# A change to a kernel

A Trainium2 kernel in raw Bass. Each change is traced through the code before it is run; then its result is given, and at the end why.

## The inputs

From the reference program:

~~~python
D_MODEL = 1024
BATCH = 1
SEQ = 256
DEPTH = 2
N_META = 16
D_ATTN = 512
D_REC = 512
D_MIX = D_ATTN + D_REC
ATTN_HEADS = 4
ATTN_HEAD_DIM = 64
V_HEAD_DIM = 2 * ATTN_HEAD_DIM
ROPE_DIM = ATTN_HEAD_DIM // 4
ROPE_THETA = 500000.0
REC_BLOCKS = 8
REC_BLOCK_DIM = D_REC // REC_BLOCKS
CONV_WIDTH = 4
LRU_C = 8.0
D_FF = -(-8 * D_MODEL // (3 * 256)) * 256
Q_BLOCK = 128
EPS = 1e-6
N_IN = 3 * D_ATTN + 2 * D_REC
GRID_W = 64
CTX_LEN = 256
NEG_INF = -1e30
MIX_WIDTH = D_MODEL
A_GROUPS = 4
A_CHUNK = 128
A_WIDTH = MIX_WIDTH // 2
A_GDIM = A_WIDTH // A_GROUPS
B_HEADS = 8
B_WIDTH = MIX_WIDTH - A_WIDTH
B_HDIM = B_WIDTH // B_HEADS
NA_ROWS = 8
NA_COLS = 16
NA_QCB = NA_COLS
NA_KCB = 2 * NA_COLS
C_HEADS = 16
C_KV_HEADS = 4
C_HDIM = D_MODEL // C_HEADS
C_QBLOCK = 128
ROPE_THETA_2 = 10000.0
D_FF_2 = 2816
CONV_W = 3
N_EVEN = (DEPTH + 1) // 2
N_ODD = DEPTH // 2
IN_AB = 2 * A_WIDTH + 3 * B_WIDTH
IN_C = (C_HEADS + 2 * C_KV_HEADS) * C_HDIM
_drawn_inputs = setup_inputs
def setup_inputs(seed=0):
    out = dict(first_inputs(seed))
    for name, value in second_inputs(seed + 1).items():
        if name != "x":
            out[name + "_2"] = value
    return out
def setup_inputs(seed=0):
    import zlib
    import numpy as np
    out = dict(_drawn_inputs(seed))
    spreads = {}
    factors = {'q_norm_g': 5.636,
     'k_norm_g': 4.985,
     'lambda_q2': 4.035,
     'subln_g': 3.866,
     'b_rg': 8.0,
     'b_ig': 8.0,
     'rec_norm_g': 3.589,
     'norm_ffn_g': 3.559,
     'a_b_s_2': 46.448,
     'a_v_g_2': 64.0,
     'b_rpb_2': 64.0,
     'c_q_g_2': 64.0,
     'c_k_g_2': 64.0,
     'conv_b_2': 52.867,
     'ctx_2': 3.201,
     'c_ctx_2': 3.305,
     'b_ada_2': 8.0,
     'norm_g_2': 6.278}
    for name, (base, spread) in spreads.items():
        noise = np.random.default_rng([zlib.crc32(name.encode()), seed]).standard_normal(out[name].shape)
        drawn = base * np.exp(spread * noise) if base else spread * noise
        out[name] = __import__('jax').numpy.asarray(drawn.astype(out[name].dtype))
    for name, factor in factors.items():
        out[name] = (out[name] * factor).astype(out[name].dtype)
    return out
~~~

## The kernel

This version passes the check below. Parts that the changes do not touch are left out, as marked.

~~~python
import math
from contextlib import ExitStack
import numpy as np
import concourse.bass as bass
from concourse import mybir
F32 = mybir.dt.float32
F32R = mybir.dt.float32r
ACT = mybir.ActivationFunctionType
ALU = mybir.AluOpType
AX_X = mybir.AxisListType.X
P = 128
D = 1024
KD = D // P
META = 16
SEQ = 256
CTX = 256
T1 = META + SEQ
T2 = SEQ + CTX
FF = 2816
FT = FF // P
FH = FT // 2
EPS = 1e-6
UNITS, UNIT = 4, KD * P
RAW = 4
CH = 2048
# ... lines 26 to 48 left out
    cols = (t % 64).astype(np.float32)[:, None] * inv
# ... lines 50 to 54 left out
    ident = np.eye(P, dtype=np.float32)
    ones = np.ones((P, P), np.float32)
    bones = np.kron(np.eye(2, dtype=np.float32), np.ones((64, 64), np.float32))
    spread = np.zeros((P, P), np.float32)
# ... lines 59 to 92 left out
LAM_COLS = 2 * 4 * 64
def program(nc, hT, ctxT, params, lamv, wgate, wsb, rpb, c_both, c_first, c_second,
            w_in1, w_out1, w_gu1, w_dn1, w_ada, w_in2, w_out2, w_qkv, w_outc, w_up2, w_dn2, out):
    ctx = ExitStack()
    with ctx:
        def sb(name, cols, dt=F32):
            return ctx.enter_context(nc.sbuf_tensor(name, [P, cols], dt))
        sems = {}
        def S(name):
            if name not in sems:
                sems[name] = ctx.enter_context(nc.semaphore(name))
            return sems[name]
        TH = T1 + CTX
# ... lines 106 to 108 left out
        raw = sb("raw", RAW * CH)
# ... lines 110 to 125 stand in the diff
        AH_t = sb("AH_t", FH * 512, F32R)
        AL_t = sb("AL_t", FH * 512, F32R)
        PA = ctx.enter_context(nc.psum_tensor("PA", [P, 4, 512], F32))
        PB = ctx.enter_context(nc.psum_tensor("PB", [P, 4, 512], F32))
        def tiles(t, start, n, width):
            return t[:, start:start + n * width].rearrange("p (n w) -> p n w", w=width)
        H = tiles(H_t, 0, KD, TH)
        XH, XL = tiles(XH_t, 0, KD, 512), tiles(XL_t, 0, KD, 512)
        XHf = tiles(XH_t.bitcast(F32), 0, KD, 512)
        RAWV = tiles(raw, 0, RAW, CH)
        WHf = WH_t.bitcast(F32)
        AH, AL = tiles(AH_t, 0, FH, 512), tiles(AL_t, 0, FH, 512)
# ... lines 138 to 144 stand in the diff
        eps = small[:, 0:1]
        nlam = small[:, 1:3]
        gsub = small[:, 3:5]
        nls = small[:, 5:13]
        pls = small[:, 13:21]
# ... lines 150 to 152 left out
        lsum = small[:, 33:37]
        cqg8 = small[:, 37:38]
# ... lines 155 to 157 left out
        A_MIX, G_MIX, A_FFN, G_FFN = range(4)
        total = {}
        def take(key, n):
            base = total.get(key, 0)
# ... lines 162 to 176 stand in the diff
                self.t0 = take("tile", n * self.tps)
                self.u0 = take("unit", n * self.tps * self.units)
                self.a0 = take("of_act", {"copy": n * self.outs, "glu": n}.get(kind, 0))
                self.d0 = take("of_dve", {"add": n * self.outs, "glu": n, "conv": n * self.outs}.get(kind, 0))
                self.h0 = take("hid", n if kind in ("glu", "conv") else 0)
                self.c0 = take("conv", n if kind == "conv" else 0)
                self.next = None
# ... lines 184 to 192 stand in the diff
                r, part = self.chunk(s, q)
                return 2 * (r // RAW) + (part + 1 if self.units == 1 else 2) + i * 2
            def place(self, s, q):
                return (self.u0 + (self.tps * s + q) * self.units) % UNITS * UNIT
# ... lines 197 to 214 left out
                        return rows
# ... lines 216 to 223 stand in the diff
        H2 = H[:, :, META:TH]
        prj1 = tiles(big, 0, 20, T1)
        prj2 = tiles(big, 0, 20, 512)
        lins = []
        def linear(*a, **k):
            L = Linear(*a, **k)
            if lins:
                lins[-1].next = L
# ... lines 232 to 237 stand in the diff
                self.index = take("n_sum", 1)
                self.q0 = take("n_sq", KD)
                self.a0 = take("n_acc", KD - 1)
                self.r0 = take("n_rt", 1)
                self.x0 = take("n_xn", KD)
                self.h0 = take("n_hi", KD * len(groups) if kind == "pre" else 0)
                self.xr0 = take("x_ready", KD * len(groups) if kind == "pre" else 0)
                self.p0 = take("post", KD if kind == "post" else 0)
                self.stat = None
# ... lines 247 to 262 stand in the diff
            return lambda k: ("x_ready", n.value("x_ready", k))
        def all_ready():
            v = total["x_ready"]
            return lambda k: ("x_ready", v)
# ... lines 267 to 272 left out
        writers = []
# ... lines 274 to 291 stand in the diff
            both = [(0, SEQ, (l, 0, A_MIX), (0, 0)), (SEQ, T2, (l, 1, A_MIX), (0, 1))]
# ... lines 293 to 295 left out
            if l == 0:
                plan.append(("linear", linear("copy", w_in2, 10, T2, XV, rdy, dst=prj2)))
                plan.append(("mix2", 0))
                mixed = lambda k: ("g_ready", k + 1) if k < 4 else ("a_low", 4 * (k - 3))
            else:
                plan.append(("linear", linear("copy", w_qkv, 4, SEQ, XV, rdy, dst=prj2)))
# ... lines 302 to 326 stand in the diff
        conv = [[tmp[:, F0 + (2 * j + x) * 512:F0 + (2 * j + x + 1) * 512] for x in range(2)] for j in range(2)]
# ... lines 328 to 331 left out
        def av(l, v, n0, n):
            return tiles(ada, l * 96, 48, 2)[:, n0:n0 + n, v]
        def shiftc(l, shift, k):
            return av(l, shift[1], shift[0] + k, 1)
        GR = 4 * T1
# ... lines 337 to 352 left out
        m1_AT = [tmp[:, 1536 + j * 384:1536 + (j + 1) * 384] for j in range(2)]
# ... lines 354 to 360 stand in the diff
        tail_mask = cphase[:, M0:M0 + T1]
# ... lines 362 to 390 left out
        m3_RHf = [AL_t.bitcast(F32)[:, 4352 + g * SEQ:4352 + (g + 1) * SEQ] for g in range(3)]
# ... lines 392 to 399 stand in the diff
                        body(i, s)
            else:
                groups = 0
            for s in range(groups * step, n):
                body(0, s)
        def first(i, s, n):
# ... lines 406 to 425 stand in the diff
                slot = r % RAW
# ... lines 427 to 465 stand in the diff
                    pe.wait_ge(S("of_dve"), L.d0)
                T, (hi, lo) = L.T, L.rhs
                def body(i, s):
                    for oo in range(L.outs):
# ... lines 470 to 481 left out
                        for n in range(L.kt):
# ... lines 483 to 487 left out
                            for m, (W, X) in enumerate(((WH_t, hi), (WH_t, lo), (WL_t, hi))):
                                mm = pe.matmul(PA[:, o % 4, 0:T], W[:, c:c + P], X[:, k, 0:T],
                                               start=(n == 0 and m == 0), stop=(n == L.kt - 1 and m == 2))
# ... lines 491 to 510 stand in the diff
                    pe.wait_ge(S("n_rt"), n.r0)
                pe.matmul(PB[:, 0, 0:n.T], ones, acc[:, 0:n.T], start=True, stop=True).then_inc(S("n_sum"), 1)
# ... lines 513 to 710 left out
            def mix3_pe(before):
# ... lines 712 to 755 left out
                def value(v, kb):
# ... lines 757 to 765 stand in the diff
                    linear_pe(x)
# ... lines 767 to 772 stand in the diff
# ... lines 773 to 776 left out
        def _(dve):
            count = [0]
            def link(ins):
                count[0] += 1
                ins.then_inc(S("dve_chain"), 1)
                dve.wait_ge(S("dve_chain"), count[0])
            def split_lo(L, i, s, q):
                r, part = L.chunk(s, q)
                w = L.place(s, q)
                dve.wait_ge(S("w_hi"), L.tile(i, s, q))
                dve.tensor_tensor(WL_t[:, w:w + L.cols], RAWV[:, r % RAW, part * UNIT:part * UNIT + L.cols],
                                  WHf[:, w:w + L.cols], ALU.subtract).then_inc(raw_done[r % RAW], L.units)
# ... lines 789 to 795 left out
            def linear_dve(L):
# ... lines 797 to 801 left out
                def body(i, s):
                    todo = L.freed(i, s)
                    def splits(q):
                        for x in todo[q]:
                            split_lo(*x)
                    if L.kind == "add":
                        for q in range(L.outs):
                            dve.wait_ge(S("out_ready"), L.tile(i, s, q))
# ... lines 810 to 829 left out
                        dve.wait_ge(S("out_ready"), L.tile(i, s, 1))
# ... lines 831 to 835 left out
                    elif L.kind == "conv":
# ... lines 837 to 846 left out
                        for x in range(2):
# ... lines 848 to 850 left out
                            dve.scalar_tensor_tensor(c[:, :, 0:SEQ - 1], ps[:, :, 1:SEQ], tap(o, 2), c[:, :, 0:SEQ - 1],
                                                     ALU.mult, ALU.add).then_inc(S("of_dve"), 1)
# ... lines 853 to 855 left out
# ... lines 856 to 868 stand in the diff
                T = n.T
# ... lines 870 to 877 stand in the diff
                        dve.wait_ge(S(done), n.value(done, k - 4))
                    for a, b, gain, _ in n.groups:
                        g = pcol(gain, k) if isinstance(gain[0], str) else modc(*gain, k)
                        ins = dve.scalar_tensor_tensor(xnb[k % 4][:, a:b], n.src[:, k, a:b], g, rt[:, a:b],
                                                       ALU.mult, ALU.mult)
                    ins.then_inc(S("n_xn"), 1)
                def low(k):
                    for g, (a, b, _, shift) in enumerate(n.groups):
# ... lines 886 to 888 left out
                        else:
                            ins = dve.scalar_tensor_tensor(XL[:, k, a:b], xnb[k % 4][:, a:b], shiftc(n.l, shift, k),
                                                           XHf[:, k, a:b], ALU.add, ALU.subtract)
                        ins.then_inc(S("x_ready"), 1)
                def update(k):
                    dve.wait_ge(S("n_xn"), n.value("n_xn", k))
                    dve.tensor_tensor(H2[:, k, 0:T], H2[:, k, 0:T], xnb[k % 4][:, 0:T], ALU.add).then_inc(S("post"), 1)
                lag = 1 if n.kind == "post" or len(n.groups) == 2 else 2
                for k in range(KD + lag):
                    if k < KD:
# ... lines 899 to 961 stand in the diff
                if stage == 0:
                    dve.wait_ge(S("wg_hi"), l + 1)
                    dve.tensor_tensor(wgl_t, wg_raw, wgh_f, ALU.subtract).then_inc(S("wg_lo"), 1)
# ... lines 965 to 1178 left out
            for what, x in plan:
                if what == "linear":
# ... lines 1181 to 1190 stand in the diff
                    mix3_dve()
        @block.scalar
        def _(act):
            count = [0]
            def link(ins):
                count[0] += 1
                ins.then_inc(S("act_chain"), 1)
                act.wait_ge(S("act_chain"), count[0])
            def split_hi(L, i, s, q):
                r, part = L.chunk(s, q)
                w = L.place(s, q)
                act.wait_ge(raw_loaded[r % RAW], 16 * (r // RAW + 1) + i * 16)
                act.activation(WH_t[:, w:w + L.cols], RAWV[:, r % RAW, part * UNIT:part * UNIT + L.cols],
# ... lines 1204 to 1210 stand in the diff
                        act.wait_ge(S("n_sum"), n.index)
                    dst = acc
# ... lines 1213 to 1217 left out
            def linear_act(L):
# ... lines 1219 to 1221 left out
                def body(i, s):
                    todo = L.freed(i, s)
                    def done(q):
                        act.wait_ge(S("out_ready"), L.tile(i, s, q))
                    def splits(q):
                        for x in todo[q]:
                            split_hi(*x)
# ... lines 1229 to 1255 left out
                    elif L.kind == "conv":
                        if not first(i, s, 2) or L.tile0:
                            act.wait_ge(S("hid"), L.h0 + s - 1 + i * st)
                        for x in range(2):
# ... lines 1260 to 1262 left out
                            act.activation(conv[s % 2][x][:, 0:T], PA[:, o % 4, 0:T], ACT.Identity,
                                           bias=biasv(L.layer)[:, bass.ds(c, 1)],
                                           scale=tapv(L.layer, 1)[:, bass.ds(c, 1)]).then_inc(S("conv_mid"), 1)
# ... lines 1266 to 1268 left out
                        act.activation(g, g, ACT.Silu).then_inc(S("conv_silu"), 1)
# ... lines 1270 to 1293 stand in the diff
                T = n.T
# ... lines 1295 to 1303 stand in the diff
                            act.wait_ge(S("post"), n.value("post", k))
                            square(n.stat, k, H2[:, k, 0:n.stat.T])
                    return
                for k in range(KD):
                    act.wait_ge(S("n_xn"), n.value("n_xn", k))
                    for a, b, _, shift in n.groups:
                        x = xnb[k % 4][:, a:b]
                        if shift is None:
                            ins = act.activation(XH[:, k, a:b], x, ACT.Copy)
# ... lines 1313 to 1331 stand in the diff
                    act.activation(wgh_t, wg_raw, ACT.Copy).then_inc(S("wg_hi"), 1)
                elif stage == 1:
                    act.wait_ge(S("of_act"), L.a0 + 4)
                    for i in range(4):
                        ins = act.activation(XC[:, i, :], XR[:, i, :], ACT.Identity, bias=pcol(("cb", l), i),
                                             scale=pcol(("cw", l), 12 + i))
                    ins.then_inc(S("lr_c"), 1)
# ... lines 1339 to 1345 stand in the diff
                    for i in (2 * stage - 8, 2 * stage - 7):
                        act.activation(RG[:, i, :], PB[:, i % 2 * 2, 0:T1], ACT.Sigmoid, bias=pcol(("brg", l), i))
                        last = act.activation(IG[:, i, :], PB[:, i % 2 * 2 + 1, 0:T1], ACT.Sigmoid,
# ... lines 1349 to 1509 left out
            for idx, (what, x) in enumerate(plan):
                if what == "linear":
                    linear_act(x)
# ... lines 1513 to 1518 stand in the diff
                    mix2_act(before)
# ... lines 1520 to 1543 left out
def kernel(**inputs):
# ... lines 1545 to 1569 left out
    put("cqg", np.tile(i["c_q_g_2"][0], 2)[:, None])
# ... lines 1571 to 1583 left out
    arrays = {
# ... lines 1585 to 1593 left out
        "w_in1": np.stack([tiles_of(w_in[l], 0, KD, 2) for l in range(2)]),
# ... lines 1595 to 1601 stand in the diff
        "w_outc": tiles_of(wo, 0, KD, 2),
        "w_up2": np.stack([tiles_of(pairs(i["w_up_2"][l]), 0, KD, 2) for l in range(2)]),
# ... lines 1604 to 1615 left out
~~~

## The check

Each version is built for the chip and then run in the instruction-level simulator with its race detector on. The run must end, and the outputs must be finite and agree with the reference within bounds. A version can fail by a data race, a semaphore race, a deadlock, NaN or inf, wrong values, a read of memory that it has not written, or a refusal by the build. The simulator fills memory that was never written with NaN and refuses most reads of bytes that still belong to an earlier tile.

## Change 1, to the kernel above

~~~diff
--- before.py
+++ after.py
@@ -110,16 +110,15 @@
         WH_t = sb("WH_t", 2 * CH, F32R)
         WL_t = sb("WL_t", 2 * CH, F32R)
         Y = sb("Y", 4096)
-        tmp = sb("tmp", 5184)
-        cboth = sb("cboth", 512)
+        tmp = sb("tmp", 5120)
+        cboth = sb("cboth", 384)
         cphase = sb("cphase", 2048)
         par = sb("par", NPARAM)
         small = sb("small", 64)
         ada = sb("ada", 2 * 96)
         mod = sb("mod", 2 * 2 * 40)
-        sc = sb("sc", 64)
-        cvec_t = sb("cvec_t", 16)
-        cpart_t = sb("cpart_t", 4 * KD, F32R)
+        sc = sb("sc", 40)
+        cpad_t = sb("cpad_t", KD * 32)
         spread = sb("spread", P, F32R)
         with nc.sbuf_tensor("big", [P, 2 * FH * 512], F32) as big:
             pass
@@ -138,7 +137,6 @@
         AHf = tiles(AH_t.bitcast(F32), 0, FH, 512)
         YV = tiles(Y, 0, KD, 512)
         ident, ones, bones = cboth[:, 0:128], cboth[:, 128:256], cboth[:, 256:384]
-        adav = tiles(ada, 0, 48, 4)
         def pcol(name, i=0, n=1):
             c = PARAM[name][0] + i
             return par[:, c:c + n]
@@ -162,15 +160,15 @@
             total[key] = base + n
             return base
         class Linear:
-            def __init__(self, kind, src, n, T, rhs, ready, dst=None, tile0=0, kt=KD, ada_src=None,
-                         ada0=0, layer=0):
+            def __init__(self, kind, src, n, T, rhs, ready, dst=None, tile0=0, kt=KD, ada=None, layer=0):
                 self.kind, self.src, self.n, self.T, self.rhs, self.ready = kind, src, n, T, rhs, ready
-                self.dst, self.tile0, self.kt, self.ada_src, self.ada0, self.layer = dst, tile0, kt, ada_src, ada0, layer
+                self.dst, self.tile0, self.kt, self.ada, self.layer = dst, tile0, kt, ada, layer
                 self.outs = 2 if kt == KD else 1
                 self.cols = kt * P
-                self.mul = 2 if ada_src is not None else 1
+                self.mul = 1 if ada is None else 2
                 self.step = RAW // self.mul
-                self.tps = self.outs + 2 * (self.mul - 1)
+                self.loop = ada is None or n > KD
+                self.tps = self.outs
                 self.units = 1 if kt == KD else 2
                 self.lag = UNITS // (self.tps * self.units)
                 self.raw0 = take("raw", n * self.mul)
@@ -184,9 +182,8 @@
                 self.stat = None
                 self.lru = None
                 self.order = list(range(kt))
-                self.flush = None
             def chunk(self, s, q):
-                return self.raw0 + self.mul * s + q // 2, q % 2
+                return self.raw0 + self.mul * s, q
             def tile(self, i, s, q):
                 return self.t0 + self.tps * s + q + 1 + i * (self.step * self.tps)
             def split(self, i, s, q):
@@ -216,8 +213,7 @@
             def head(self):
                 return [(s, q) for s in range(self.lag) for q in range(self.tps)]
             def group(self, s):
-                a = self.ada0 + s
-                return self.layer * 12 + a // 2, a % 2
+                return (self.ada + s) // 2, (self.ada + s) % 2
         XV = (XH, XL)
         ACTV = (AH, AL)
         H1 = H[:, :, 0:T1]
@@ -232,6 +228,10 @@
             lins.append(L)
             return L
         plan = []
+        ada_at = [0]
+        def ada_chunks(n):
+            ada_at[0] += n
+            return ada_at[0] - n
         class Norm:
             def __init__(self, kind, l, T, src, groups, alone=False):
                 self.kind, self.l, self.T, self.src, self.groups, self.alone = kind, l, T, src, groups, alone
@@ -247,16 +247,14 @@
             def value(self, name, k):
                 return {"n_sq": self.q0 + k + 1, "n_acc": self.a0 + k, "n_xn": self.x0 + k + 1,
                         "post": self.p0 + k + 1, "x_ready": self.xr0 + (k + 1) * len(self.groups)}[name]
-        def ffn(l, T, kind, w_up, w_dn, dst, ready, ada_src=None, layer=0):
+        def ffn(l, T, kind, w_up, w_dn, dst, ready, ada_up=False, ada_down=False):
             for hf in range(2):
-                up = linear(kind, w_up[l], FH, T, XV, ready, ada_src=ada_src, ada0=2 + FH * hf, layer=layer,
+                up = linear(kind, w_up[l], FH, T, XV, ready, ada=ada_chunks(FH) if ada_up else None, layer=l,
                             tile0=FH * hf)
                 plan.append(("linear", up))
                 down_kind = "add" if (kind == "glu" or hf == 1) else "copy"
                 dn = linear(down_kind, w_dn[l], KD, T, ACTV, lambda k, h0=up.h0: ("hid", h0 + k + 1), dst=dst, kt=FH,
-                            tile0=KD * hf)
-                if ada_src is not None and hf == 1:
-                    dn.flush = layer * 12 + 11
+                            tile0=KD * hf, ada=ada_chunks(KD) if ada_down else None)
                 plan.append(("linear", dn))
             return dn
         def tiles_ready(n):
@@ -274,18 +272,21 @@
         for l in range(2):
             n = norm(writers, "pre", l, T1, H1, [(0, T1, ("mixg", l), None)])
             rdy = tiles_ready(n)
-            a = linear("copy", w_in1[l], 4, T1, XV, rdy, dst=prj1)
-            b = linear("copy", w_in1[l], 6, T1, XV, rdy, dst=prj1, tile0=8)
-            a.lru, b.lru = (l, 0), (l, 4)
-            plan += [("linear", a), ("linear", b), ("mix1", l)]
+            for tile0, n in ((0, 2), (4, 2), (8, 6)):
+                a = linear("copy", w_in1[l], n, T1, XV, rdy, dst=prj1, tile0=tile0,
+                           ada=ada_chunks(2) if l and tile0 == 0 else None)
+                a.lru = (l, tile0 // 2)
+                plan.append(("linear", a))
+            plan.append(("mix1", l))
             x0 = take("x_ready", 5)
             writers = [linear("add", w_out1[l], 2, T1, XV, lambda k, x0=x0: ("x_ready", x0 + (k + 2 if k < 4 else 1)),
-                              dst=H1, ada_src=w_ada[l], ada0=0, layer=l),
-                       linear("add", w_out1[l], 2, T1, XV, all_ready(), dst=H1, tile0=4)]
+                              dst=H1, ada=ada_chunks(2)),
+                       linear("add", w_out1[l], 2, T1, XV, all_ready(), dst=H1, tile0=4, ada=ada_chunks(2))]
             writers[0].order = [4, 5, 6, 7, 0, 1, 2, 3]
             plan += [("linear", x) for x in writers]
             n = norm(writers, "pre", l, T1, H1, [(0, T1, ("ffng", l), None)])
-            writers = [ffn(l, T1, "glu", w_gu1, w_dn1, H1, tiles_ready(n), ada_src=w_ada[l], layer=l)]
+            writers = [ffn(l, T1, "glu", w_gu1, w_dn1, H1, tiles_ready(n), ada_up=True)]
+        plan.append(("turn", ada_at[0] // 2 - 1))
         plan.append(("mods", 0))
         writers = []
         for l in range(2):
@@ -302,25 +303,30 @@
                 plan.append(("linear", linear("copy", w_qkv, 2, T2, XV, rdy, dst=prj2, tile0=8)))
                 plan.append(("mix3", 0))
                 mixed = lambda k: ("a_low", 16 + 2 * (k + 1))
-            w = linear("copy", w_out2 if l == 0 else w_outc, 4, T, XV, mixed, dst=YV)
+            w = linear("copy", w_out2 if l == 0 else w_outc, 4, T, XV, mixed, dst=YV,
+                       ada=ada_chunks(4) if l == 0 else None)
             plan.append(("linear", w))
             groups = [(0, SEQ, (l, 0, G_MIX), None), (SEQ, T2, (l, 1, G_MIX), None)][:T // SEQ]
             n = norm([w], "post", l, T, YV, groups)
             groups = [(0, SEQ, (l, 0, A_FFN), (24, 0)), (SEQ, T2, (l, 1, A_FFN), (24, 1))][:T // SEQ]
             n = norm([n], "pre", l, T, H2, groups)
-            w = ffn(l, T, "conv", w_up2, w_dn2, YV, tiles_ready(n), layer=l)
+            w = ffn(l, T, "conv", w_up2, w_dn2, YV, tiles_ready(n), ada_up=l == 0, ada_down=l == 0)
+            if l == 0:
+                plan.append(("turn", ada_at[0] // 2 - 1))
             groups = [(0, SEQ, (l, 0, G_FFN), None), (SEQ, T2, (l, 1, G_FFN), None)][:T // SEQ]
             writers = [norm([w], "post", l, T, YV, groups)]
-        cvec = cvec_t.rearrange("p (k v) -> p k v", v=2)
-        cpart = cpart_t.rearrange("p (k v) -> p k v", v=4)
-        cpartf = cpart_t.bitcast(F32).rearrange("p (k v) -> p k v", v=4)
-        adag = tiles(ada, 0, 24, 8)
-        ada_rows = Y[0:4, 0:512]
-        fold = small[0:4, 38:40]
+            if l == 0:
+                plan.append(("mods", 1))
+        assert ada_at[0] == 96
+        turned = {x + 1 for what, x in plan if what == "turn"} | {0}
+        cpad = cpad_t.rearrange("p (k v) -> p k v", v=32)
+        adag = tiles(ada, 0, 48, 4)
+        ada_rows = cphase[:, 1792:2048]
+        fold = small[:, 38:40]
         sqb = [tmp[:, 0:512], tmp[:, 512:1024]]
         rt = tmp[:, 1024:1536]
         xnb = [tmp[:, 1536 + j * 544:1536 + (j + 1) * 544] for j in range(4)]
-        acc = tmp[:, 4672:5184]
+        acc = tmp[:, 4160:4672]
         F0 = 1536 + 4 * T1
         glu_g = [tmp[:, F0 + j * T1:F0 + (j + 1) * T1] for j in range(2)]
         glu_p = [tmp[:, F0 + (2 + j) * T1:F0 + (3 + j) * T1] for j in range(2)]
@@ -354,7 +360,7 @@
         m1_P = [tiles(tmp, 2304 + j * 2 * T1, 2, T1) for j in range(2)]
         m1_A = [tmp[:, 2304 + 4 * T1 + j * T1:2304 + 4 * T1 + (j + 1) * T1] for j in range(2)]
         m1_row = [tmp[:, 2304 + 6 * T1 + j * T1:2304 + 6 * T1 + (j + 1) * T1] for j in range(2)]
-        lr_row = tmp[:, 2304 + 8 * T1:2304 + 9 * T1]
+        lr_row = Y[:, 3 * GR:3 * GR + T1]
         c1c = cphase[:, 0:T1].unsqueeze(1)
         c1s = cphase[:, T1:2 * T1].unsqueeze(1)
         M0 = 2 * T1
@@ -392,8 +398,8 @@
         m3_sums = [PB[:, 0, 0:SEQ], PB[:, 0, SEQ:T2], PB[:, 1, 0:SEQ]]
         raw_loaded = [S(f"raw_loaded{i}") for i in range(RAW)]
         raw_done = [S(f"raw_done{i}") for i in range(RAW)]
-        def repeat(eng, n, step, body):
-            groups = n // step
+        def repeat(eng, n, step, body, loop=True):
+            groups = n // step if loop else 0
             if groups >= 2:
                 with eng.Fori(0, groups) as i:
                     for s in range(step):
@@ -406,20 +412,23 @@
             return isinstance(i, int) and s < n
         def before_norm(eng, idx):
             if idx == 0:
-                eng.wait_ge(S("hT_loaded"), 16)
                 return
             eng.wait_ge(S("mods"), 1)
             eng.wait_ge(S("ctx_loaded"), 16)
+        head = lins[0].head()
+        ada_done = [x + 1 for what, x in plan if what == "turn"]
         qkv2 = lins[[what for what, x in plan if what in ("linear", "mix3")].index("mix3") - 1]
         qkv_done = [x.a0 + x.n * x.outs for x in lins if x.lru and x.lru[1] == 4]
         block = ctx.enter_context(nc.Block())
         @block.sync
         def _(sp):
+            for k in range(0, KD, 2):
+                sp.dma_start(H1[:, k:k + 2, :], hT[k * P:(k + 2) * P].rearrange("(k p) t -> p k t", p=P)).then_inc(
+                    S(f"hT_loaded{k // 2}"), 16)
+            sp.dma_start(cboth[:, :], c_both[:, 0:384]).then_inc(S("cboth_loaded"), 16)
             sp.dma_start(par[:, :], params).then_inc(S("par_loaded"), 16)
-            sp.dma_start(tmp[:, 4096:4096 + LAM_COLS], lamv).then_inc(S("par_loaded"), 16)
-            sp.dma_start(cboth[:, :], c_both).then_inc(S("cboth_loaded"), 16)
-            sp.dma_start(H1, hT.rearrange("(k p) t -> p k t", p=P)).then_inc(S("hT_loaded"), 16)
-            sp.dma_start(H2[:, :, SEQ:T2], ctxT.rearrange("(k p) t -> p k t", p=P)).then_inc(S("ctx_loaded"), 16)
+            sp.dma_start(tmp[:, 4480:4608], c_both[:, 384:512]).then_inc(S("lam_loaded"), 16)
+            sp.dma_start(tmp[:, 4608:4608 + LAM_COLS], lamv).then_inc(S("lam_loaded"), 16)
             nf = c_first.shape[1]
             def load(i, s, L, which):
                 r = L.raw0 + L.mul * s + which
@@ -427,39 +436,41 @@
                 if not first(i, r, RAW):
                     sp.wait_ge(raw_done[slot], 2 * (r // RAW) + i * 2)
                 if which:
-                    src = L.ada_src[L.ada0 + s + i * L.step]
+                    src = w_ada[L.ada + s + i * L.step]
                 elif L.kt == KD:
                     src = L.src[(L.tile0 if L.kind in ("glu", "conv") else L.tile0 // 2) + s + i * L.step]
                 else:
                     src = L.src[L.tile0 + s + i * L.step]
-                sp.dma_start(RAWV[:, slot, 0:(CH if which else L.outs * L.cols)], src).then_inc(raw_loaded[slot], 16)
+                sp.dma_start(RAWV[:, slot, 0:(1024 if which else L.outs * L.cols)], src).then_inc(raw_loaded[slot], 16)
             for idx, (what, L) in enumerate(plan):
                 if what == "linear":
                     if L.lru and L.lru[1] == 4:
                         if L.lru[0]:
-                            sp.wait_ge(S("n_sum"), plan[idx - 2][1].index + 1)
+                            sp.wait_ge(S("n_sum"), plan[idx - 3][1].index + 1)
                         sp.dma_start(wg_raw, wgate[L.lru[0]]).then_inc(S("wg_loaded"), 16)
                     def body(i, s, L=L):
                         for which in range(L.mul):
                             load(i, s, L, which)
-                    repeat(sp, L.n, L.step, body)
+                    repeat(sp, L.n, L.step, body, L.loop)
                     if L is lins[0]:
                         sp.dma_start(cphase[:, 0:nf], c_first).then_inc(S("cfirst_loaded"), 16)
-            sp.wait_ge(S("post"), total["post"])
-            sp.dma_start(out.rearrange("(k p) t -> p k t", p=P), H2[:, :, 0:SEQ]).then_inc(S("stored"), 16)
-            sp.wait_ge(S("stored"), 16)
+                        sp.dma_start(H2[:, :, SEQ:T2], ctxT.rearrange("(k p) t -> p k t", p=P)).then_inc(
+                            S("ctx_loaded"), 16)
+            for k in range(0, KD, 2):
+                sp.wait_ge(S("post"), total["post"] - KD + k + 2)
+                sp.dma_start(out[k * P:(k + 2) * P].rearrange("(k p) t -> p k t", p=P),
+                             H2[:, k:k + 2, 0:SEQ]).then_inc(S("stored"), 16)
+            sp.wait_ge(S("stored"), 16 * KD // 2)
         @block.tensor
         def _(pe):
             def turn_ada(G, i):
                 pe.wait_ge(S("ada_row"), G + 1 + i)
                 if G:
                     pe.wait_ge(S("ada_free"), G + i)
-                for t in range(4):
+                for t in range(2):
                     mm = pe.matmul(PB[:, 2, 2 * t:2 * t + 2], ada_rows[:, t * P:(t + 1) * P], fold, start=True, stop=True)
                 mm.then_inc(S("ada_col"), 1)
             def linear_pe(L):
-                if L.flush is not None:
-                    turn_ada(L.flush, 0)
                 if L.a0:
                     pe.wait_ge(S("of_act"), L.a0)
                 if L.d0:
@@ -491,20 +502,19 @@
                         mm.then_inc(S("out_ready"), 1)
                     if L.lru:
                         lru_pe(L.lru[0], L.lru[1] + s)
-                    if L.ada_src is not None:
+                    if L.ada is not None:
                         G, half = L.group(s)
-                        if half == 0 and L.ada0 + s:
+                        r = L.raw0 + 2 * s + 1
+                        if half == 0 and not (isinstance(i, int) and G in turned):
                             turn_ada(G - 1, i)
-                        for q in (2, 3):
-                            w = L.place(s, q)
-                            pe.wait_ge(raw_done[L.chunk(s, q)[0] % RAW], L.split(i, s, q))
-                            for n in range(2):
-                                k = 4 * half + 2 * (q - 2) + n
-                                for m, W in enumerate((WH_t, WL_t)):
-                                    mm = pe.matmul(PB[0:4, 1, :], cpart[:, k, :], W[:, w + n * 512:w + (n + 1) * 512],
-                                                   start=(k == 0 and m == 0), stop=(k == KD - 1 and m == 1))
-                            mm.then_inc(S("out_ready"), 1)
-                repeat(pe, L.n, L.step, body)
+                        pe.wait_ge(raw_loaded[r % RAW], 16 * (r // RAW + 1) + i * 16)
+                        if half == 0 and G:
+                            pe.wait_ge(S("ada_row"), G + i)
+                        for j in range(4):
+                            mm = pe.matmul(PB[32 * j:32 * j + 32, 1, 0:256], cpad[:, 4 * half + j, :],
+                                           RAWV[:, r % RAW, j * 256:(j + 1) * 256], start=(half == 0), stop=(half == 1))
+                        mm.then_inc(raw_done[r % RAW], 2)
+                repeat(pe, L.n, L.step, body, L.loop)
             def norm_pe(n):
                 pe.wait_ge(S("n_acc"), n.value("n_acc", KD - 1))
                 if n.r0:
@@ -757,9 +767,7 @@
                     g = (v // 2) // 4 * 2 + v % 2
                     return m3_V[:, kb, g * 64:(g + 1) * 64]
                 attend_pe(32, 32, scores, lambda u: range(4), value, lambda v: (0, v % 2 * 64, 0), lambda t: None)
-            pe.wait_ge(S("cvec_ready"), 2)
             pe.wait_ge(S("cboth_loaded"), 16)
-            pe.wait_ge(S("spread_ready"), 1)
             before = None
             for what, x in plan:
                 if what == "linear":
@@ -767,6 +775,11 @@
                     before = x
                 elif what == "norm":
                     norm_pe(x)
+                    if x.index == 0:
+                        pe.wait_ge(S("cvec_ready"), 2)
+                        pe.wait_ge(S("spread_ready"), 1)
+                elif what == "turn":
+                    turn_ada(x, 0)
                 elif what == "mix1":
                     mix1_pe(x)
                 elif what == "mix2":
@@ -856,13 +869,10 @@
                         dve.tensor_tensor(a, a, g, ALU.mult).then_inc(S("conv_prod"), 1)
                         splits(1)
                         hidden_low(i, s, a)
-                    if L.kind != "glu":
-                        for q in range(L.outs, L.tps):
-                            splits(q)
                     if L.lru:
                         lru_dve(L.lru[0], L.lru[1] + s)
                 m = max(L.n - L.lag, 0)
-                repeat(dve, m, L.step, body)
+                repeat(dve, m, L.step, body, L.loop)
                 for s in range(m, L.n):
                     body(0, s)
             def norm_dve(n):
@@ -870,8 +880,13 @@
                 if n.alone:
                     for k in range(1, KD):
                         accumulate(n, k)
+                if n.index == 0:
+                    split_lo(lins[0], 0, *head[0])
                 dve.wait_ge(S("n_rt"), n.r0 + 1)
                 link(dve.reciprocal(rt[:, 0:T], rt[:, 0:T]))
+                if n.index == 0:
+                    split_lo(lins[0], 0, *head[1])
+                    dve.wait_ge(S("par_loaded"), 16)
                 def scale(k):
                     if k >= 4:
                         done = "x_ready" if n.kind == "pre" else "post"
@@ -899,63 +914,64 @@
                         scale(k)
                     if k >= lag and n.kind == "pre":
                         low(k - lag)
+                    if n.index == 0 and k in (5, 6):
+                        split_lo(lins[0], 0, *head[k - 3])
                     if k >= 1 and n.kind == "post":
                         update(k - 1)
                         if n.stat and k >= 2:
                             accumulate(n.stat, k - 2)
                 if n.stat:
                     accumulate(n.stat, KD - 1)
+            def columns_dve():
+                dve.wait_ge(S("par_loaded"), 16)
+                dve.wait_ge(S("lam_loaded"), 32)
+                for j in range(4):
+                    a = 4608 + j * 128
+                    last = dve.tensor_tensor_reduce(tmp[:, 4416:4480], tmp[:, a:a + 64], tmp[:, a + 64:a + 128], 1.0, 0.0,
+                                                    ALU.mult, ALU.add, lsum[:, j:j + 1])
+                    link(last)
+                dve.tensor_scalar(cqg8, pcol("cqg"), 0.125, None, ALU.mult).then_inc(S("lam_dot"), 1)
+                for l in range(2):
+                    li = 0.8 - 0.6 * math.exp(-0.3 * l)
+                    dve.tensor_scalar(gsub[:, l:l + 1], pcol(("subg", l)), 1.0 - li, None, ALU.mult)
+                dve.wait_ge(S("lam_exp"), 1)
+                for l in range(2):
+                    li = 0.8 - 0.6 * math.exp(-0.3 * l)
+                    dve.scalar_tensor_tensor(nlam[:, l:l + 1], lsum[:, 2 * l + 1:2 * l + 2], -li,
+                                             lsum[:, 2 * l:2 * l + 1], ALU.add, ALU.subtract)
+                dve.wait_ge(S("lru_exp"), 1)
+                e, z, z2, p = (sc[:, 8 * j:8 * j + 8] for j in range(4))
+                link(dve.tensor_scalar(z, e, 2.0, None, ALU.add))
+                link(dve.reciprocal(z, z))
+                link(dve.tensor_tensor(z, z, e, ALU.mult))
+                link(dve.tensor_tensor(z2, z, z, ALU.mult))
+                link(dve.tensor_scalar(p, z2, 1.0 / 17, None, ALU.mult))
+                for c in (15, 13, 11, 9, 7, 5, 3):
+                    link(dve.scalar_tensor_tensor(p, p, 1.0 / c, z2, ALU.add, ALU.mult))
+                link(dve.scalar_tensor_tensor(p, p, 1.0, z, ALU.add, ALU.mult))
+                link(dve.tensor_scalar(z2, pcol("lru", 0, 8), 0.0, 8.0, ALU.min, ALU.mult))
+                link(dve.scalar_tensor_tensor(nls, p, -16.0, z2, ALU.mult, ALU.add))
+                dve.tensor_scalar(pls, nls, -1.0, None, ALU.mult).then_inc(S("nls_ready"), 1)
             dve.memset(small[:, 0:1], EPS).then_inc(S("eps_ready"), 1)
-            dve.wait_ge(S("cvec_hi"), 1)
-            dve.tensor_tensor(cpart[:, :, 2:4], cvec, cpartf[:, :, 0:2], ALU.subtract).then_inc(S("cvec_ready"), 1)
+            dve.memset(cpad_t[:, :], 0.0).then_inc(S("cpad_zero"), 1)
             dve.wait_ge(S("cboth_loaded"), 16)
-            dve.tensor_tensor(fold, ident[0:4, 0:2], ident[0:4, 2:4], ALU.add).then_inc(S("cvec_ready"), 1)
-            dve.wait_ge(S("par_loaded"), 32)
-            for j in range(4):
-                a = 4096 + j * 128
-                last = dve.tensor_tensor_reduce(sc[:, 0:64], tmp[:, a:a + 64], tmp[:, a + 64:a + 128], 1.0, 0.0,
-                                                ALU.mult, ALU.add, lsum[:, j:j + 1])
-                link(last)
-            dve.tensor_scalar(cqg8, pcol("cqg"), 0.125, None, ALU.mult).then_inc(S("lam_dot"), 1)
-            for l in range(2):
-                li = 0.8 - 0.6 * math.exp(-0.3 * l)
-                dve.tensor_scalar(gsub[:, l:l + 1], pcol(("subg", l)), 1.0 - li, None, ALU.mult)
-            dve.wait_ge(S("lam_exp"), 1)
-            for l in range(2):
-                li = 0.8 - 0.6 * math.exp(-0.3 * l)
-                dve.scalar_tensor_tensor(nlam[:, l:l + 1], lsum[:, 2 * l + 1:2 * l + 2], -li,
-                                         lsum[:, 2 * l:2 * l + 1], ALU.add, ALU.subtract)
-            dve.wait_ge(S("lru_exp"), 1)
-            e, z, z2, p = (sc[:, 8 * j:8 * j + 8] for j in range(4))
-            link(dve.tensor_scalar(z, e, 2.0, None, ALU.add))
-            link(dve.reciprocal(z, z))
-            link(dve.tensor_tensor(z, z, e, ALU.mult))
-            link(dve.tensor_tensor(z2, z, z, ALU.mult))
-            link(dve.tensor_scalar(p, z2, 1.0 / 17, None, ALU.mult))
-            for c in (15, 13, 11, 9, 7, 5, 3):
-                link(dve.scalar_tensor_tensor(p, p, 1.0 / c, z2, ALU.add, ALU.mult))
-            link(dve.scalar_tensor_tensor(p, p, 1.0, z, ALU.add, ALU.mult))
-            link(dve.tensor_scalar(z2, pcol("lru", 0, 8), 0.0, 8.0, ALU.min, ALU.mult))
-            link(dve.scalar_tensor_tensor(nls, p, -16.0, z2, ALU.mult, ALU.add))
-            dve.tensor_scalar(pls, nls, -1.0, None, ALU.mult).then_inc(S("nls_ready"), 1)
-            for s, q in lins[0].head():
-                split_lo(lins[0], 0, s, q)
-            def mods_dve():
-                dve.wait_ge(S("ada_free"), 24)
-                for l in range(2):
-                    for v in range(2):
-                        link(dve.tensor_tensor(av(l, v, 0, 48), av(l, v, 0, 48), pcol(("bada", l), 0, 48), ALU.add))
-                for l in range(2):
-                    for v in range(2):
-                        def m(what):
-                            c = ((l * 2 + v) * 5 + what) * 8
-                            return mod[:, c:c + 8]
-                        def g(j):
-                            return pcol(("ng", l), 8 * j, 8)
-                        dve.scalar_tensor_tensor(m(A_MIX), av(l, v, 8, 8), 1.0, g(0), ALU.add, ALU.mult)
-                        dve.tensor_tensor(m(G_MIX), av(l, v, 16, 8), g(1), ALU.mult)
-                        dve.scalar_tensor_tensor(m(A_FFN), av(l, v, 32, 8), 1.0, g(2), ALU.add, ALU.mult)
-                        last = dve.tensor_tensor(m(G_FFN), av(l, v, 40, 8), g(3), ALU.mult)
+            link(dve.tensor_tensor(fold, ident[:, 0:2], ident[:, 32:34], ALU.add))
+            link(dve.tensor_tensor(fold, fold, ident[:, 64:66], ALU.add))
+            dve.tensor_tensor(fold, fold, ident[:, 96:98], ALU.add).then_inc(S("cvec_ready"), 1)
+            def mods_dve(l):
+                dve.wait_ge(S("ada_free"), ada_done[l])
+                for v in range(2):
+                    link(dve.tensor_tensor(av(l, v, 0, 48), av(l, v, 0, 48), pcol(("bada", l), 0, 48), ALU.add))
+                for v in range(2):
+                    def m(what):
+                        c = ((l * 2 + v) * 5 + what) * 8
+                        return mod[:, c:c + 8]
+                    def g(j):
+                        return pcol(("ng", l), 8 * j, 8)
+                    dve.scalar_tensor_tensor(m(A_MIX), av(l, v, 8, 8), 1.0, g(0), ALU.add, ALU.mult)
+                    dve.tensor_tensor(m(G_MIX), av(l, v, 16, 8), g(1), ALU.mult)
+                    dve.scalar_tensor_tensor(m(A_FFN), av(l, v, 32, 8), 1.0, g(2), ALU.add, ALU.mult)
+                    last = dve.tensor_tensor(m(G_FFN), av(l, v, 40, 8), g(3), ALU.mult)
                 link(last)
                 dve.tensor_copy(sc[:, 32:33], sc[:, 0:1]).then_inc(S("mods"), 1)
             def lru_dve(l, stage):
@@ -1181,10 +1197,12 @@
                     linear_dve(x)
                 elif what == "norm":
                     norm_dve(x)
+                    if x.index == 0:
+                        columns_dve()
                 elif what == "mix1":
                     mix1_dve(x)
                 elif what == "mods":
-                    mods_dve()
+                    mods_dve(x)
                 elif what == "mix2":
                     mix2_dve()
                 elif what == "mix3":
@@ -1204,7 +1222,7 @@
                                ACT.Copy).then_inc(S("w_hi"), 1)
             def ada_columns(G, i):
                 act.wait_ge(S("ada_col"), G + 1 + i)
-                act.activation(adag[:, G + i, :], PB[:, 2, 0:8], ACT.Copy).then_inc(S("ada_free"), 1)
+                act.activation(adag[:, G + i, :], PB[:, 2, 0:4], ACT.Copy).then_inc(S("ada_free"), 1)
             def square(n, k, src):
                 if k == 0:
                     if n.index:
@@ -1270,24 +1288,23 @@
                         splits(1)
                         act.wait_ge(S("conv_prod"), L.c0 + s + 1 + i * st)
                         hidden_high(i, s, conv[s % 2][0][:, 0:T])
-                    if L.ada_src is not None:
+                    if L.ada is not None:
                         G, half = L.group(s)
-                        if half == 0 and L.ada0 + s:
+                        if half == 0 and not (isinstance(i, int) and G in turned):
                             ada_columns(G - 1, i)
-                        for q in (L.outs, L.outs + 1):
-                            done(q)
-                            splits(q)
                         if half == 1:
-                            act.activation(ada_rows, PB[0:4, 1, :], ACT.Copy).then_inc(S("ada_row"), 1)
+                            r = L.raw0 + 2 * s + 1
+                            act.wait_ge(raw_done[r % RAW], 2 * (r // RAW) + 2 + i * 2)
+                            if G:
+                                act.wait_ge(S("ada_col"), G + i)
+                            act.activation(ada_rows, PB[:, 1, 0:256], ACT.Copy).then_inc(S("ada_row"), 1)
                     if L.lru:
                         lru_act(L.lru[0], L.lru[1] + s, L)
                     if L.kind == "glu":
                         act.wait_ge(S("of_dve"), L.d0 + s + 1 + i * st)
                         hidden_high(i, s, glu_p[s % 2])
-                if L.flush is not None:
-                    ada_columns(L.flush, 0)
                 m = max(L.n - L.lag, 0)
-                repeat(act, m, L.step, body)
+                repeat(act, m, L.step, body, L.loop)
                 for s in range(m, L.n):
                     body(0, s)
             def norm_act(n, idx):
@@ -1295,9 +1312,15 @@
                 if n.alone:
                     before_norm(act, idx)
                     for k in range(KD):
+                        if idx == 0:
+                            act.wait_ge(S(f"hT_loaded{k // 2}"), 16)
                         square(n, k, n.src[:, k, 0:T])
+                if idx == 0:
+                    split_hi(lins[0], 0, *head[0])
                 act.wait_ge(S("n_sum"), n.index + 1)
                 act.activation(rt[:, 0:T], PB[:, 0, 0:T], ACT.Sqrt, bias=eps, scale=1.0 / D).then_inc(S("n_rt"), 1)
+                if idx == 0:
+                    split_hi(lins[0], 0, *head[1])
                 if n.kind == "post":
                     if n.stat:
                         for k in range(KD):
@@ -1313,19 +1336,20 @@
                         else:
                             ins = act.activation(XH[:, k, a:b], x, ACT.Identity, bias=shiftc(n.l, shift, k))
                         ins.then_inc(S("n_hi"), 1)
-            act.wait_ge(S("par_loaded"), 32)
-            act.activation(cvec_t[:, :], pcol("cvec", 0, 16), ACT.Silu).then_inc(S("cvec_silu"), 1)
-            act.wait_ge(S("cvec_silu"), 1)
-            act.activation(cpart[:, :, 0:2], cvec, ACT.Copy).then_inc(S("cvec_hi"), 1)
-            act.wait_ge(S("lam_dot"), 1)
-            act.activation(lsum, lsum, ACT.Exp).then_inc(S("lam_exp"), 1)
-            link(act.activation(sc[:, 0:8], pcol("lru", 0, 8), ACT.Abs))
-            act.activation(sc[:, 0:8], sc[:, 0:8], ACT.Exp, scale=-1.0).then_inc(S("lru_exp"), 1)
-            act.wait_ge(S("cboth_loaded"), 16)
-            act.activation(spread[:, :], cboth[:, 384:512], ACT.Copy).then_inc(S("spread_ready"), 1)
+                    if idx == 0 and k in (3, 4):
+                        split_hi(lins[0], 0, *head[k - 1])
             act.wait_ge(S("eps_ready"), 1)
-            for s, q in lins[0].head():
-                split_hi(lins[0], 0, s, q)
+            def columns_act():
+                act.wait_ge(S("par_loaded"), 16)
+                act.wait_ge(S("cpad_zero"), 1)
+                act.activation(cpad[:, :, 0:2], pcol("cvec", 0, 16).rearrange("p (k v) -> p k v", v=2),
+                               ACT.Silu).then_inc(S("cvec_ready"), 1)
+                act.wait_ge(S("lam_loaded"), 32)
+                act.activation(spread[:, :], tmp[:, 4480:4608], ACT.Copy).then_inc(S("spread_ready"), 1)
+                act.wait_ge(S("lam_dot"), 1)
+                act.activation(lsum, lsum, ACT.Exp).then_inc(S("lam_exp"), 1)
+                link(act.activation(sc[:, 0:8], pcol("lru", 0, 8), ACT.Abs))
+                act.activation(sc[:, 0:8], sc[:, 0:8], ACT.Exp, scale=-1.0).then_inc(S("lru_exp"), 1)
             def lru_act(l, stage, L):
                 if stage == 0:
                     act.wait_ge(S("wg_loaded"), 16 * (l + 1))
@@ -1339,7 +1363,7 @@
                 elif stage == 3:
                     act.wait_ge(S("lr_xc"), l + 1)
                     act.activation(XCH, XC, ACT.Copy).then_inc(S("lr_xh"), 1)
-                    act.wait_ge(S("of_act"), L.a0 + 8)
+                    act.wait_ge(S("of_act"), L.a0 + 4)
                     act.activation(GA, GA, ACT.Gelu_apprx_tanh)
                 elif stage in (4, 5):
                     act.wait_ge(S("lr_g"), 2 * l + stage - 3)
@@ -1513,6 +1537,10 @@
                     before = x
                 elif what == "norm":
                     norm_act(x, idx)
+                    if idx == 0:
+                        columns_act()
+                elif what == "turn":
+                    ada_columns(x, 0)
                 elif what == "mix1":
                     mix1_act(x, before)
                 elif what == "mix2":
@@ -1595,7 +1623,7 @@
         "w_out1": np.stack([tiles_of(i["w_out"][l], 0, KD, 2) for l in range(2)]),
         "w_gu1": np.stack([tiles_of(pairs(i["w_gu"][l]), 0, KD, 2) for l in range(2)]),
         "w_dn1": np.stack([down(i["w_down"][l]) for l in range(2)]),
-        "w_ada": i["w_ada_2"].reshape(2, 2, 4, P, 12, 512).transpose(0, 4, 1, 3, 2, 5).reshape(2, 24, P, CH),
+        "w_ada": i["w_ada_2"].reshape(2, 2, 4, P, 24, 256).transpose(0, 4, 1, 3, 2, 5).reshape(96, P, 1024),
         "w_in2": tiles_of(i["w_in_ab_2"][0], 0, KD, 2),
         "w_out2": tiles_of(i["w_out_ab_2"][0], 0, KD, 2),
         "w_qkv": tiles_of(wq, 0, KD, 2),
~~~

### Trace

1. Hunks in order.
   - Buffers: `tmp` 5120, `cboth` 384, `sc` 40; `cvec_t` and `cpart_t` go, `cpad_t` (256) comes. `adav` goes.
   - `Linear`: `ada`, `loop`, `tps = outs`; `chunk`, `group` altered, `flush` gone.
   - Plan: `ada_chunks`, first projection in three linears, "turn" entries, `mods` twice.
   - `ada_rows` to `cphase[:, 1792:2048]`, `acc` to 4160:4672, `lr_row` to `Y`.
   - `repeat(..., loop)`; SP: split H1, lam and out DMAs; `plan[idx - 3]`.
   - PE: ada matmuls from `RAWV` into four quadrants of PB bank 1; `turn_ada` with two blocks.
   - DVE and ACT: head splits inside norm 0, setup in `columns_*`, `mods_dve(l)`.
   - Host: `w_ada` as 96 chunks [P, 1024].

2. Space. Removed words: 64+128+24+16+32 = 264. Added: 256. SBUF shrinks by 8 words per partition. `tmp[:, 4608:4608 + LAM_COLS]` ends at 5120, inside.

3. Chunk count. Phase one: l=0 gives 2+2, 11, 11 = 26; l=1 gives 2, 2+2, 11, 11 = 28, so 54. Phase two: 4, 11, 8, 11, 8 = 42. The sum 96 satisfies `assert ada_at[0] == 96`. The turns are 26 and 47; `turned` is {0, 27, 48}; `ada_done` is [27, 48]. Layer 0 needs groups 0..23, available at 27. `adag` has 48 groups of 4 columns, so groups 24..47 are columns 96..191, which is `av(1, ...)`.

4. Values. Host axes after the transpose are l, g, half, p, j, 256. PE uses `cpad[:, 4 * half + j, :]`, the matching K block. Output row 32j+v holds a partial for v; the other rows come from zero columns of `cpad`. `fold` sums `ident` columns 0, 32, 64, 96 (+v), adding the four rows. `turn_ada` then gives [128, 2] per block, two blocks, four columns. The values agree.

5. Is the quadrant accumulation legal? `PB[32*j:32*j+32, 1, 0:256]` starts at 0/32/64/96, column tile positions the Trainium skill allows. A `start` clears the bank only in the quadrants written, so j=1 does not clear j=0. Operands are both F32, K=128. Between halves of one group, could another write hit bank 1? Group 7 is chunks 14 and 15, with a down linear between, writing PA. Chunks 68 and 69 adjoin up and down; 76 and 77 likewise. Norms lie at even boundaries and use bank 0.

6. Raw slots. Each slot use must yield two increments of `raw_done`. A weight raw gives 2×1 or 1×2 from `split_lo`; an ada raw gives 2 from the last PE matmul, and matmuls complete in order. Could DVE and PE increments be confused? The next load of the slot waits for the full `2 * (r // RAW)`, and the next increment follows that load. The counts are ordered.

7. Loop of the ups, n=11, step 2. SP and PE: five trips, tail s=10. ACT and DVE: m=9, four trips, then s=8, 9, 10. Slots advance by four raws, units by four, PA banks by four, groups by one. For `ada=4`, i=0, s=0: G=2, turn(1), waits `ada_row` 2 and `ada_free` 1. At i=3: turn(4), waits 5 and 4. At s=10: chunk 14, G=7, half 0, i=0. For `ada=15`, s=0 is half 1 of G=7, and s=1 is G=8. ACT issues matching `ada_columns(G - 1, i)`. Short linears are unrolled by `loop` false.

8. Reuse of rows. ACT waits `ada_col` ≥ G+i before rewriting `ada_rows`, so turn G-1 has read them. PE waits `ada_row` ≥ G+i before restarting bank 1, so ACT has read it. Both closed.

9. Does the three-way split deadlock over `wg_loaded`? SP now loads both early linears before `wgate`. At l=0 these are raws 0..3, no wait. At l=1, raws R..R+3 are weight, ada, weight, ada, then R+4 and R+5. R is released by head splits in the previous linear. R+5 waits R+1, released by PE in body s=0. ACT stage 0 waits `wg_loaded` at s=0, but PE's turn(12) and R+1 matmuls need only `ada_row` 13 and earlier work from printed lines. PE proceeds, SP issues `wgate`, ACT continues. `lru_pe`'s early stages are left out. `plan[idx - 3]` is the norm. `L.a0 + 4` at stage 3 now belongs to the second linear, whose four outputs are the old 5..8.

10. Norm 0. Four heads: ACT splits 0 before `n_sum`, 1 after `n_rt`, 2 and 3 after k=3, 4. DVE follows with 0, 1, then k=5, 6. DVE `low(3)` at k=5 needs `n_hi` of k=3, issued before ACT's third split. `scale(4)` needs `low(0)`, done at k=2. No cycle. ACT waits each `hT_loaded`; DVE reads H1 after `n_rt`, which follows all squares. `par_loaded` is waited before the gains.

11. Setup. `cpad` is zeroed (`cpad_zero`), then filled by ACT; PE waits `cvec_ready` 2, one from each engine. Fold adds are linked. `tmp[:, 4416:4480]` overlaps norm 0's `acc` (to 4432), yet DVE gets there after `n_rt`, hence after PE's read. lam data at 4480:5120 meets neither `acc[:, 0:272]` nor `m1_row`, which ends at 4480.

12. `acc` at 4160:4672 equals `conv[1][1]` and overlaps `m1_row`. Is it written while conv data live? conv[1][1] is last used at s=9; ACT's `hidden_high` waits `conv_prod`, and the second down's square comes later on ACT. In reverse, conv writes on ACT follow its `n_sum` wait. For `m1_row`, the output projection waits x0+5 first; the readers of that row are left out.

13. `mods_dve(1)` follows turn 47 and the post norm; ACT reads layer 1 shifts only after `n_xn` of the next pre norm, which DVE issues after the mods. The `mods` ≥ 1 wait suffices. Stores wait post −6, −4, −2, 0; the `stored` total is 64.

14. `ada_rows` shares `cphase` with constants. The widths of `c_first` and `c_second` are left out, as are mix2 and mix3 scratch in `tmp`, and other uses of `Y` past 3·1088 (`lr_row` ends at 3536 of 4096). No printed line shows a clash.

15. Nothing printed fails. The riskiest new access is the group held in PB bank 1 and `cphase` across linears, closed by `pe.wait_ge(S("ada_row"), G + i)` and ACT's `ada_col` wait. What remains is a hidden overlap in `cphase` or `tmp`. The forecast is a pass.

Verdict before the run: it passes the check (chance of passing: 73 in 100).

### Result

The version passed the check.

## Why change 1 passed

A near version deadlocked:

~~~text
DeadlockException: Deadlock detected!
simulate(): machine quiescent with 53 timeline(s) still parked — deadlock:
  core 0 I-12559: parked on SemWait { wait: SyncWait { sync_type: semaphore, id: 126, ant_name: Some("of_act"), wait_mode: sem_ge_imm, wait_value: Some(12), wait_reg: None }, receive_overhead_ns: 8 }
  core 0 I-1355: parked on SemWait { wait: SyncWait { sync_type: semaphore, id: 130, ant_name: Some("lr_sg"), wait_mode: sem_ge_imm, wait_value: Some(1), wait_reg: None }, receive_overhead_ns: 29 }
[cut]
~~~

From that version to this one:

~~~diff
--- before.py
+++ after.py
@@ -1364,5 +1364,5 @@
                     act.wait_ge(S("lr_xc"), l + 1)
                     act.activation(XCH, XC, ACT.Copy).then_inc(S("lr_xh"), 1)
-                    act.wait_ge(S("of_act"), L.a0 + 8)
+                    act.wait_ge(S("of_act"), L.a0 + 4)
                     act.activation(GA, GA, ACT.Gelu_apprx_tanh)
                 elif stage in (4, 5):
~~~

The place most likely to break is the count behind the Gelu in `lru_act`. The old code ran stages 0 to 3 in one linear of `n` 4, so at layer 0 `L.a0` was 0 and `L.a0 + 8` meant eight copies. The change splits that linear: `a.lru = (l, tile0 // 2)` gives stage 3 to the second short linear. `take("of_act", {"copy": n * self.outs, ...})` makes its `L.a0` 4, since the first counts 2 × 2. Its own four outputs bring the count to 8, and `act.wait_ge(S("of_act"), L.a0 + 4)` asks for exactly that.

The near version kept `L.a0 + 8`, which is 12. The message prints that value: `of_act`, `sem_ge_imm`, 12. Copies 9 to 12 belong to the third linear (`tile0` 8, count 8 to 20). The ACT program reaches that linear only after stage 3, so it waits for increments that lie behind its own wait. The lines that emit `of_act` are left out, so ACT as emitter is likely. The other parked instruction printed (the message counts 53 parked timelines and is cut), on `lr_sg` at 1, likely waits for the sigmoids of stage 4, also behind the stuck wait.

The rule comes from the code: a wait must not need increments that follow it in the same instruction stream. The message shows the deadlock.

The trace in hindsight. The forecast was right. Step 9 decided it: "`L.a0 + 4` at stage 3 now belongs to the second linear, whose four outputs are the old 5..8", which recounts as 4 + 4 = 8. It stated the equality without running the other value, and step 15 named the PB bank 1 group as the riskiest access instead.

Steps 9, 12 and 14 leaned on left-out lines: the early stages of `lru_pe`, the readers of `m1_row`, and the widths of `c_first` and `c_second`. The pass settles those doubts for the simulated run only; it settles nothing about the chip.

To carry over. When one linear is split into several, recompute every wait written as a base plus a constant, such as `L.a0 + 8`, from the new base, and check that the target does not need increments that follow the wait in the same instruction stream.
